# A change to a kernel

A Trainium2 kernel in raw Bass. Each change is traced through the code before it is run; then its result is given, and at the end why.

## The inputs

From the reference program:

~~~python
D_MODEL = 1024
BATCH = 1
SEQ = 256
DEPTH = 2
DEC_BATCH = 8
DEC_SEQ = 4
PAST_LEN = 1024
PAGE_SIZE = 128
HG_HEADS = 4
HG_DIM = 128
HG_WIDTH = HG_HEADS * HG_DIM
SSM_HEADS = 8
SSM_HEAD_DIM = 64
SSM_WIDTH = SSM_HEADS * SSM_HEAD_DIM
SSM_GROUPS = 2
SSM_STATE = 128
SSM_CONV = 4
SSM_CONV_DIM = SSM_WIDTH + 2 * SSM_GROUPS * SSM_STATE
ATT_WINDOWS = (128, 512, 2048)
ATT_DILATIONS = (1, 4, 16)
ATT_N_GROUPS = 3
ATT_HEADS = 4
ATT_HEAD_DIM = 64
ATT_WIDTH = ATT_HEADS * ATT_HEAD_DIM
ATT_KEYS = 128
ATT_BLOCK = 128
ATT_SCALE = ATT_HEAD_DIM ** -0.5
SCAN_CHUNK = 64
OFF_HG = 0
OFF_SSM = OFF_HG + 4 * HG_WIDTH
OFF_ATT = OFF_SSM + SSM_WIDTH + SSM_CONV_DIM + SSM_HEADS
OFF_GATE = OFF_ATT + ATT_N_GROUPS * 3 * ATT_WIDTH
N_IN = OFF_GATE + 3 * D_MODEL
D_FF = 11 * D_MODEL // 4
N_EXPERTS = 8
TOP_K = 2
D_FF_EXPERT = 7 * D_MODEL // 2
N_DENSE = (DEPTH + 1) // 2
N_MOE = DEPTH // 2
EPS = 1e-6
kernel_name = 'hybrid_hgrn2_ssd_dilated_decoder_step'
~~~

The reference program's inputs, by name, type and shape:

~~~text
x_prompt: float32 [1, 256, 1024]
x_sample: float32 [8, 4, 1024]
state_hgrn: float32 [2, 8, 4, 128, 128]
state_ssm: float32 [2, 8, 8, 64, 128]
state_conv: float32 [2, 8, 3, 1024]
cache_kv_w128: float32 [2, 8, 128, 2, 4, 64]
cache_kv_w512: float32 [2, 8, 512, 2, 4, 64]
cache_kv_w2048: float32 [2, 8, 1024, 2, 4, 64]
w_in: float32 [2, 1024, 8968]
mix_norm: float32 [2, 1024]
hgrn_lb_logits: float32 [2, 512]
hgrn_norm: float32 [2, 128]
ssm_conv_w: float32 [2, 4, 1024]
ssm_conv_b: float32 [2, 1024]
ssm_dt_bias: float32 [2, 8]
ssm_a_log: float32 [2, 8]
ssm_d: float32 [2, 8]
ssm_norm: float32 [2, 512]
att_q_norm: float32 [2, 3, 64]
att_k_norm: float32 [2, 3, 64]
w_out_hgrn: float32 [2, 512, 1024]
w_out_ssm: float32 [2, 512, 1024]
w_out_att: float32 [2, 256, 1024]
w_o: float32 [2, 1024, 1024]
ffn_norm: float32 [2, 1024]
w_ffn_up: float32 [1, 1024, 5632]
w_ffn_down: float32 [1, 2816, 1024]
w_router: float32 [1, 1024, 8]
w_moe_up: float32 [1, 8, 1024, 7168]
w_moe_down: float32 [1, 8, 3584, 1024]
~~~

## The kernel

This version passes the check below. Parts that the changes do not touch are left out, as marked.

~~~python
from contextlib import ExitStack
import concourse.bass as bass
from concourse import mybir
F32 = mybir.dt.float32
I32 = mybir.dt.int32
U32 = mybir.dt.uint32
ALU = mybir.AluOpType
ACT = mybir.ActivationFunctionType
AX = mybir.AxisListType
P = 128
D = 1024
KT = D // P
TP, DB, DS = 256, 8, 4
TS = DB * DS
T = TP + TS
DEPTH = 2
HH, SH, AH = 4, 8, 4
AG = 3
CONV = 4
TAIL = CONV - 1
NEXP = 8
FF = 11 * D // 4
FE = 7 * D // 2
EPS = 1e-6
NEG = -1e30
LN_MIN = 1e-19
SCALE = 64 ** -0.5
OFF_SSM = 4 * HH * P
OFF_DT = OFF_SSM + 512 + 1024
OFF_ATT = OFF_DT + SH
N_IN = OFF_ATT + AG * 3 * 256 + 3 * D
BLK = [(0, 128), (128, 128), (256, 32)]
LEVELS = [1, 2, 4, 8, 16, 32, 64, 128]
PADW = TAIL + TP
PADT = PADW + DB * (TAIL + DS)
CW = PADT - TAIL
SLAB = 4096
RING = 3
MRING = 7
NCH = FE // 512
NDT = FF // P
V_MIX, V_FFN, V_CW, V_CB, V_SN, V_HN, V_LB, V_QN, V_KN, V_N = 0, 8, 16, 48, 56, 60, 61, 65, 68, 71
NS_HG, NS_SSM, NS_AG, NS_OUT, NS_WO = 4, 3, 11, 3, 2
NS_MIX = NS_HG + NS_SSM + NS_AG + NS_OUT + NS_WO
NS_DUP, NS_DDN = 11, 8
NS_DENSE = NS_DUP + NS_DDN
PER = dict(
# ... lines 48 to 59 left out
def hybrid_decoder(nc, x_prompt, x_sample, state_hgrn, state_ssm, state_conv, cache_kv_w128, cache_kv_w512,
# ... lines 61 to 66 left out
    with ctx:
        def sb(name, shape, dt=F32):
            return ctx.enter_context(nc.sbuf_tensor(name, shape, dt))
        def sem(name):
            return ctx.enter_context(nc.semaphore(name))
# ... lines 72 to 75 left out
        xT = sb("xT", [P, KT, T])
        hT = sb("hT", [P, KT, T])
        arena = sb("arena", [P, 14720])
        def view(base, at, *shape):
            n = 1
            for s in shape:
                n *= s
            v = base[:, at:at + n]
            if len(shape) == 2:
                v = v.rearrange("p (a b) -> p a b", a=shape[0])
            elif len(shape) == 3:
                v = v.rearrange("p (a b c) -> p a b c", a=shape[0], b=shape[1])
            return v
# ... lines 89 to 96 left out
        G = view(arena, A0, 4, T)
# ... lines 98 to 145 left out
        yrows = view(arena, 0, 3, D)
        htok = view(arena, 0, 3, D)
        Pm = view(arena, 3072, 3, P)
        Pc = view(arena, 3456, 3, P)
        Cm = arena[:, 3840:3840 + T]
        hg = view(arena, 4128, KT, P)
        ex = [arena[:, 5152 + 512 * i:5664 + 512 * i] for i in range(2)]
        hid = [arena[:, 6176 + 512 * i:6688 + 512 * i] for i in range(2)]
        hidT = [view(arena, 7200 + 512 * i, 4, P) for i in range(2)]
        yb = arena[:, 8224:9248]
        lg = view(arena, 9248, 3, NEXP)
        top = view(arena, 9272, 3, NEXP)
        topi = view(arena, 9296, 3, NEXP).bitcast(U32)
        topf = view(arena, 9320, 3, NEXP)
        pick = view(arena, 9344, 2, NEXP)
        chosen = view(arena, 9360, 3, NEXP)
        comb = view(arena, 9384, 3, NEXP)
        rank = view(arena, 9408, 3, NEXP)
        rw = view(arena, 9432, 3, 4)
        chosenT = arena[0:NEXP, 9444:9444 + T]
        placeT = arena[0:NEXP, 9732:9732 + T]
        rcount = arena[0:1, 10020:10024]
        rounds = arena[0:1, 10024:10025].bitcast(I32)
        wr = view(arena, 10032, KT, NEXP)
        assert 12576 + 4 * T <= 14720
        sc = [view(arena, 4608 + 768 * i, 2, 384) for i in range(2)]
        PT = [view(arena, 6144 + 768 * i, 2, 384) for i in range(2)]
# ... lines 173 to 182 left out
        iota = sb("iota", [P, P])
# ... lines 184 to 196 left out
        bank = [ctx.enter_context(nc.psum_tensor(f"bank{i}", [P, 512], F32)) for i in range(8)]
        signals = {name: sem(name) for name in PER}
        raised = dict.fromkeys(PER, 0)
        def at(name, L, k=1):
            return signals[name], L * PER[name] + k
        def up(name):
            raised[name] += 1
            return signals[name], 1
# ... lines 205 to 218 left out
        def job(key, b):
            assert key not in jobs, key
            jobs[key] = (b, fills[b])
            fills[b] += 1
        acc_n = [0]
        def acc_job(key):
            job(key, 5 + acc_n[0] % 3)
            acc_n[0] += 1
        def level_banks(i):
            return (0, 1, 2) if i % 2 == 0 else (3, 4, 2)
        def level_end(L, i):
            return ("lvl", L, i, 0 if i == 7 else 2 if LEVELS[i] < DS else 1)
# ... lines 231 to 324 left out
        def plan_dense(L):
            job(("norm", L, 1), 0)
            for s in range(NS_DUP):
                for t in range(4):
                    acc_job(("up", L, s, t))
            for m in range(KT):
                acc_job(("down", L, m))
# ... lines 332 to 352 left out
        def filled(key):
            b, n = jobs[key]
            return bank_filled[b], n + 1
        def drained(key):
            b, n = jobs[key]
            return bank_drained[b], n + 1
        def psum(key):
            return bank[jobs[key][0]]
        slabs = []
        def rows_slab(w, r0, nr, c0, nc_):
            v = w[r0 * P:(r0 + nr) * P, c0:c0 + nc_].rearrange("(k p) n -> p k n", p=P)
            h = nr // 2
            return [(0, v[:, 0:h, :]), (h * nc_, v[:, h:nr, :])]
# ... lines 366 to 393 left out
        NSLAB = len(slabs)
        def slab(n, nr, w):
            return slot[n % RING][:, 0:nr * w].rearrange("p (k n) -> p k n", k=nr)
        def tail4(v):
            return v.rearrange("p (b i) -> p b i", i=DS)
        def load_rounds(eng):
            eng.wait_ge(rounds_ready, 1)
            return eng.value_load(rounds, min_val=1, max_val=-(-T // P))
        block = ctx.enter_context(nc.Block())
        LOOP = dict(m_sel=1, m_gathered=3, m_hg=2, m_weights=1, m_gu=14, m_exp=7, m_hid=7, m_turned=7, m_hidT=7,
                    m_down=7, m_y=2, m_scattered=8, m_added=8)
        loop_signals = {name: sem(name) for name in LOOP}
        loop_raised = dict.fromkeys(LOOP, 0)
        w_router_in, rounds_ready, rank_moved, dve_loop, chosen_exp, chosen_exped, chosen_ready, places_ready = map(
            sem, ("w_router_in", "rounds_ready", "rank_moved", "dve_loop", "chosen_exp", "chosen_exped",
                  "chosen_ready", "places_ready"))
        NDVE = 5 + 3 * NCH
        def lat(name, it, k):
            return loop_signals[name], (it + 1) * LOOP[name] + k
        def lup(name):
            loop_raised[name] += 1
            return loop_signals[name], 1
        def advance(eng, *names):
            for name in names:
                eng.sem_inc(loop_signals[name], LOOP[name])
# ... lines 419 to 425 left out
        PERSLOT = len(eslabs) // MRING
        def eslot(n):
            return (n + RING) % MRING
        def eslab_in(it, n):
            q = eslot(n)
            before = len(range(q, NSLAB, RING)) if q < RING else 0
            return slab_in[q], 32 * (before + it * PERSLOT + n // MRING + 1)
        def eslab_used(it, n):
            kind, c = eslabs[n]
            if kind == "d":
                return lat("m_down", it, c + 1)
            return lat("m_gu", it, 2 * c + (1 if kind == "g" else 2))
# ... lines 438 to 468 left out
        def _(pool):
            count = [0]
            def step(ins):
                count[0] += 1
                ins.then_inc(pool_order, 1)
                pool.wait_ge(pool_order, count[0])
            def say(ins, name, L, k=1):
                ins.then_inc(*up(name))
                pool.wait_ge(*at(name, L, k))
# ... lines 478 to 538 left out
            cI = hT[:, 3, 0:TS].bitcast(I32)
            gp.iota(cI, pattern=[[1, TS]], base=0, channel_multiplier=0).then_inc(consts_ready, 1)
            def store(dst, src):
                pool.dma_start(dst, src).then_inc(stored, 16)
                stores[0] += 1
            def hst_store(dst, src):
                pool.dma_start(dst, src).then_inc(st_out, 16)
            for L in range(DEPTH):
# ... lines 547 to 639 left out
                for which in range(2):
                    for b in range(DB):
# ... lines 642 to 653 left out
                        c2048 = cache_kv_w2048[L, b].rearrange("(m r) two h d -> m r two (h d)", r=16)
                        pool.dma_start(dst[:, 0, :], c128[:, which, :]).then_inc(k_in[b % 2], 16)
                        pool.dma_start(dst[:, 1:5, :], c512[:, :, which, :]).then_inc(k_in[b % 2], 16)
                        pool.dma_start(dst[0:64, 5:9, :], c2048[:, 0:4, which, :]).then_inc(k_in[b % 2], 16)
                for m in range(KT):
                    pool.wait_ge(*drained(("out", L, 2, m)))
# ... lines 660 to 671 left out
        def _(pe):
# ... lines 673 to 675 left out
            def open_bank(key):
                b, n = jobs[key]
                assert opened[b] == n, key
                opened[b] += 1
                if n > 0:
                    pe.wait_ge(bank_drained[b], n)
                return bank[b]
            def close_bank(ins, key):
                ins.then_inc(bank_filled[jobs[key][0]], 1)
            def put(out, lhsT, rhs, start=True, stop=True):
                return mm(out, lhsT, rhs, start=start, stop=stop, skip_group_check=True)
            def turn(out, in_):
                k, m = in_.shape
                if m == P:
                    return nc.tensor.transpose(out, in_, ident[0:k, 0:k])
                return put(out, in_, ident[0:k, 0:k])
            def take_slab(nr, w):
                n = n_slab[0]
                pe.wait_ge(slab_in[n % RING], 32 * (n // RING + 1))
                return slab(n, nr, w)
            def contract(key, w, c0, nk, src, width=P):
                acc = open_bank(key)
                for k in range(nk):
                    ins = put(acc[0:width, 0:T], w[:, k, c0:c0 + width], src[:, k, :], k == 0, k == nk - 1)
                return ins
            def proj_slab(L, keys, between=None, nk=KT, src=None):
                w = take_slab(nk, P * len(keys))
                for i, key in enumerate(keys):
                    ins = contract(key, w, P * i, nk, hT if src is None else src)
                    close_bank(ins, key)
                    if between is not None and i < len(keys) - 1:
                        between(i)
                n_slab[0] += 1
                if between is not None:
                    between(len(keys) - 1)
            def mean_over_features(L, which):
                acc = open_bank(("norm", L, which))
                pe.wait_ge(*at("x_squared", L, which + 1))
                for k in range(KT):
                    ins = put(acc[:, 0:T], ones[:, :], hT[:, k, :], k == 0, k == KT - 1)
                close_bank(ins, ("norm", L, which))
            def token_rows(key, src, blk, tiles):
                t0, n = BLK[blk]
                acc = open_bank(key)
                for i, m in enumerate(tiles):
                    ins = turn(acc[0:n, P * i:P * i + P], src[:, m, t0:t0 + n])
                close_bank(ins, key)
# ... lines 723 to 788 left out
            def ssd_rows(L):
# ... lines 790 to 810 left out
                for g in range(2):
                    acc = open_bank(("cb", L, g))
                    B, C = xs[:, 4 + g, :], xs[:, 6 + g, :]
# ... lines 814 to 816 left out
            def ssd_head(L, h):
                acc = open_bank(("wdecay", L, h))
                close_bank(put(acc[:, 0:T], sel[:, h, :], dts[0:SH, 2, :]), ("wdecay", L, h))
# ... lines 820 to 868 left out
            def qk_norms(L):
                for g in range(AG):
                    for k in range(4):
                        acc = open_bank(("qk_m", L, g, k))
                        if k == 0:
                            pe.wait_ge(*at("qk_sq", L, g + 1))
                        close_bank(put(acc[:, 0:T], pairs[:, :], qsq[:, k, :]), ("qk_m", L, g, k))
                for g in range(AG):
                    pe.wait_ge(*at("qk_ready", L, g + 1))
                    for b in range(3):
                        token_rows(("kvtok", L, g, b), att, b, range(6 * g + 2, 6 * g + 6))
            def scores(L, n):
                h, tb = n // 2, n % 2
                j, r = h // 2, 64 * (h % 2)
                for k in range(tb + 1):
                    acc = open_bank(("sc", L, n, k))
                    for g in range(AG):
                        ins = put(acc[:, P * g:P * g + P], att[r:r + 64, 6 * g + j, P * tb:P * tb + P],
                                  att[r:r + 64, 6 * g + 2 + j, P * k:P * k + P])
                    close_bank(ins, ("sc", L, n, k))
# ... lines 889 to 1011 left out
                    def between(i):
                        if s < 4 and i % 2 == 1:
                            level(L, 2 * s + i // 2)
                            if 2 * s + i // 2 == 0:
                                level(L, "same")
# ... lines 1017 to 1122 left out
            for k in range(6):
                pe.wait_ge(*drained(("htok", k // 2, k % 2)))
            pe.wait_ge(*drained(("place", 0)))
            pe.wait_ge(*drained(("count", 0)))
            advance(pe, "m_gathered", "m_gu", "m_turned", "m_down", "m_scattered")
            G_, U_, T_, Y_ = (bank[0], bank[1]), (bank[2], bank[3]), bank[4], (bank[5], bank[6])
            sbanks = (7, 4, 0, 1, 2, 3, 7, 4)
            nr = load_rounds(pe)
            with pe.Fori(0, nr) as r:
                with pe.Fori(0, NEXP) as e:
                    it = r * NEXP + e
                    pe.wait_ge(*lat("m_added", it, 0))
                    pe.wait_ge(*lat("m_sel", it, 1))
                    for half in range(2):
                        for i in range(4):
                            m = 4 * half + i
                            for b, (t0, n) in enumerate(BLK):
                                ins = put(bank[half][:, P * i:P * i + P], htok[0:n, b, P * m:P * m + P], Pm[0:n, b, :],
                                          b == 0, b == 2)
                        ins.then_inc(*lup("m_gathered"))
                    for b, (t0, n) in enumerate(BLK):
                        ins = turn(bank[2][:, t0:t0 + n], Pc[0:n, b, :])
                    ins.then_inc(*lup("m_gathered"))
                    for c in range(NCH + 1):
                        if c < NCH:
                            if c == 0:
                                pe.wait_ge(*lat("m_hg", it, 2))
                                pe.wait_ge(*lat("m_weights", it, 1))
                            if c >= 2:
                                pe.wait_ge(*lat("m_hid", it, c - 1))
                            for which, bb in (("g", G_), ("u", U_)):
                                n = eslabs.index((which, c))
                                pe.wait_ge(*eslab_in(it, n))
                                w = slot[eslot(n)].rearrange("p (k n) -> p k n", k=KT)
                                for k in range(KT):
                                    ins = put(bb[c % 2][:, :], hg[:, k, :], w[:, k, :], k == 0, k == KT - 1)
                                ins.then_inc(*lup("m_gu"))
                        if c > 0:
                            d = c - 1
                            pe.wait_ge(*lat("m_hid", it, d + 1))
                            if d > 0:
                                pe.wait_ge(*lat("m_hidT", it, d))
                            for i in range(4):
                                ins = turn(T_[:, P * i:P * i + P], hid[d % 2][:, P * i:P * i + P])
                            ins.then_inc(*lup("m_turned"))
                            n = eslabs.index(("d", d))
                            pe.wait_ge(*eslab_in(it, n))
                            pe.wait_ge(*lat("m_hidT", it, d + 1))
                            w = slot[eslot(n)].rearrange("p (k n) -> p k n", k=4)
                            for i in range(4):
                                for half in range(2):
                                    ins = put(Y_[half][:, :], hidT[d % 2][:, i, :], w[:, i, 512 * half:512 * half + 512],
                                              d == 0 and i == 0, d == NCH - 1 and i == 3)
                            ins.then_inc(*lup("m_down"))
                    pe.wait_ge(*lat("m_y", it, 2))
                    for m, q in enumerate(sbanks):
                        if m >= 6:
                            pe.wait_ge(*lat("m_added", it, m - 5))
                        put(bank[q][:, 0:T], yb[:, P * m:P * m + P], Cm).then_inc(*lup("m_scattered"))
            pe.wait_ge(*lat("m_added", (nr - 1) * NEXP + NEXP - 1, 8))
# ... lines 1183 to 1186 left out
        def _(act):
            count = [0]
            def step(ins):
                count[0] += 1
                ins.then_inc(act_order, 1)
                act.wait_ge(act_order, count[0])
            def say(ins, name, L, k=1):
                ins.then_inc(*up(name))
                act.wait_ge(*at(name, L, k))
            def empty(ins, key):
                ins.then_inc(bank_drained[jobs[key][0]], 1)
                act.wait_ge(*drained(key))
            def fn(out, in_, f, **kw):
                return nc.scalar.activation(out, in_, f, **kw)
            def copy_out(out, key, src):
                act.wait_ge(*filled(key))
                empty(fn(out, src, ACT.Copy), key)
            def features_mean(L, which):
                if L > 0 and which == 0:
                    act.wait_ge(*drained(("down", L - 1, KT - 1)))
# ... lines 1207 to 1216 left out
            def level_decay(L, i):
                act.wait_ge(*at("lvl_dist", L, i + 1))
                w = T if LEVELS[i] <= 16 else TP
                say(fn(dist[:, :, 0:w], dist[:, :, 0:w], ACT.Exp), "lvl_decay", L, i + 1)
# ... lines 1221 to 1266 left out
            def ssd_decays(L, h):
                act.wait_ge(*drained(("wdecay", L, h)))
                w = wb[h % 2]
                step(fn(w[:, 0:384], w[:, 0:384], ACT.Exp))
                say(fn(w[0:TS, 384:416], w[0:TS, 384:416], ACT.Exp), "w_exp", L, h + 1)
# ... lines 1272 to 1396 left out
            def dense(L):
                features_mean(L, 1)
                for s in range(NS_DUP):
                    for t in range(2):
                        key = ("up", L, s, t)
                        if s >= 2:
                            act.wait_ge(*drained(("up", L, s - 2, 2 + t)))
                        act.wait_ge(*filled(key))
                        ins = fn(ffe[s % 2][:, t, :], psum(key)[:, 0:T], ACT.Exp, scale=-1.0)
                        ins.then_inc(up_exp, 1)
                        act.wait_ge(up_exp, 2 * s + t + 1)
# ... lines 1408 to 1441 left out
            advance(act, "m_hg", "m_exp", "m_hidT", "m_y")
            nr = load_rounds(act)
            with act.Fori(0, nr) as r:
                with act.Fori(0, NEXP) as e:
                    it = r * NEXP + e
                    act.wait_ge(*lat("m_gu", it, 0))
                    for half in range(2):
                        act.wait_ge(*lat("m_gathered", it, half + 1))
                        fn(hg[:, 4 * half:4 * half + 4, :].rearrange("p a b -> p (a b)"), bank[half][:, :],
                           ACT.Copy).then_inc(*lup("m_hg"))
                    for c in range(NCH + 1):
                        if c < NCH:
                            act.wait_ge(*lat("m_hid", it, max(c - 1, 0)))
                            act.wait_ge(*lat("m_gu", it, 2 * c + 1))
                            fn(ex[c % 2], bank[c % 2][:, :], ACT.Exp, scale=-1.0).then_inc(*lup("m_exp"))
                        if c > 0:
                            d = c - 1
                            act.wait_ge(*lat("m_turned", it, d + 1))
                            act.wait_ge(*lat("m_down", it, max(d - 1, 0)))
                            fn(hidT[d % 2].rearrange("p a b -> p (a b)"), bank[4][:, :], ACT.Copy
                               ).then_inc(*lup("m_hidT"))
                    act.wait_ge(*lat("m_scattered", it, 0))
                    act.wait_ge(*lat("m_down", it, NCH))
                    for half in range(2):
                        fn(yb[:, 512 * half:512 * half + 512], bank[5 + half][:, :], ACT.Copy).then_inc(*lup("m_y"))
            for b, (t0, n) in enumerate(BLK):
                for k in range(2):
                    key = ("y", b, k)
                    copy_out(yrows[0:n, b, 512 * k:512 * k + 512], key, psum(key)[0:n, :])
        @block.vector
        def _(dve):
            count = [0]
            ve = nc.vector
            def step(ins):
                count[0] += 1
                ins.then_inc(dve_order, 1)
                dve.wait_ge(dve_order, count[0])
            def say(ins, name, L, k=1):
                ins.then_inc(*up(name))
                dve.wait_ge(*at(name, L, k))
            def empty(ins, key):
                ins.then_inc(bank_drained[jobs[key][0]], 1)
                dve.wait_ge(*drained(key))
            def tt(out, a, b, op):
                return ve.tensor_tensor(out, a, b, op)
            def sigmoid_of_exp(v):
                step(ve.tensor_scalar(v, v, 1.0, None, ALU.add))
                step(ve.reciprocal(v, v))
            def normalise(L, which):
                dve.wait_ge(*at("rstd_ready", L, which + 1))
                v = V_MIX if which == 0 else V_FFN
                for m in range(KT):
                    ins = ve.scalar_tensor_tensor(hT[:, m, :], xT[:, m, :], vecs[:, L, v + m:v + m + 1], rstd,
                                                  ALU.mult, ALU.mult)
                    if m < KT - 1:
                        step(ins)
                    else:
                        say(ins, "h_ready", L, which + 1)
# ... lines 1500 to 1593 left out
            def gate_tiles(L, s):
                a, b = max(4 * s, 18), min(4 * s + 4, 42)
                dve.wait_ge(*drained(("proj", L, 28 + b - 1)))
                for t in range(b - a):
                    dve.wait_ge(*drained(("proj", L, 28 + a + t)))
                sigmoid_of_exp(gates[:, a - 18:b - 18, :])
# ... lines 1600 to 1670 left out
            def ssd_head(L, h):
                key = ("wdecay", L, h)
                dve.wait_ge(*filled(key))
                w, a = wb[h % 2], psum(key)
                if h == 0:
                    dve.wait_ge(*drained(("tokc", L)))
                step(ve.tensor_scalar(w[:, 0:TP], a[:, 0:TP], tokc[:, 0, 0, h:h + 1], 0.0, ALU.subtract, ALU.min))
                step(ve.tensor_scalar(w[:, TP:384], a[:, P:TP], tokc[:, 1, 0, h:h + 1], 0.0, ALU.subtract, ALU.min))
                empty(ve.tensor_scalar(w[0:TS, 384:416], a[0:TS, TP:T], tokc[0:TS, 2, 0, h:h + 1], 0.0,
                                       ALU.subtract, ALU.min), key)
            def ssd_y(L, j):
                key = ("ssm_y", L, j)
                dve.wait_ge(*filled(key))
                empty(ve.scalar_tensor_tensor(yT[:, j, :], xs[:, j, :], dskip[:, L, j:j + 1], psum(key)[:, 0:T],
                                              ALU.mult, ALU.add), key)
# ... lines 1686 to 1887 left out
            for b, (t0, n) in enumerate(BLK):
# ... lines 1889 to 1899 left out
                for i in range(2):
                    step(ve.tensor_scalar(pick[0:n, i, :], iota[0:n, 0:NEXP], topf[0:n, b, i:i + 1], None, ALU.is_equal))
                step(tt(chosen[0:n, b, :], pick[0:n, 0, :], pick[0:n, 1, :], ALU.add))
                step(ve.tensor_scalar(comb[0:n, b, :], pick[0:n, 0, :], p1, None, ALU.mult))
                ins = ve.scalar_tensor_tensor(comb[0:n, b, :], pick[0:n, 1, :], p2, comb[0:n, b, :], ALU.mult, ALU.add)
# ... lines 1905 to 1919 left out
            step(ve.tensor_copy(rank[:, 0:2, :].rearrange("p b e -> p (b e)"), psum(key)[:, 0:16]))
            empty(ve.tensor_copy(rank[0:TS, 2, :], psum(key)[0:TS, 16:24]), key)
            key = ("count", 0)
            dve.wait_ge(*filled(key))
            empty(ve.tensor_reduce(rcount[:, 0:1], psum(key)[0:1, 0:NEXP], AX.X, ALU.max), key)
            step(ve.tensor_scalar(rcount[:, 1:2], rcount[:, 0:1], float(P), 1.0, ALU.is_gt, ALU.add))
            step(ve.tensor_scalar(rcount[:, 2:3], rcount[:, 0:1], 2.0 * P, None, ALU.is_gt))
            step(tt(rcount[:, 3:4], rcount[:, 1:2], rcount[:, 2:3], ALU.add))
            ins = ve.tensor_copy(rounds, rcount[:, 3:4])
            ins.then_inc(rounds_ready, 1)
            dve.wait_ge(rounds_ready, 1)
            advance(dve, "m_sel", "m_weights", "m_hid", "m_added")
            dve.sem_inc(dve_loop, NDVE)
            nr = load_rounds(dve)
            with dve.Fori(0, nr) as r:
                with dve.Fori(0, NEXP) as e:
                    it = r * NEXP + e
                    order = [0]
                    def lstep(ins):
                        order[0] += 1
                        ins.then_inc(dve_loop, 1)
                        dve.wait_ge(dve_loop, (it + 1) * NDVE + order[0])
                    dve.wait_ge(*lat("m_gathered", it, 0))
                    for b, (t0, n) in enumerate(BLK):
                        lstep(ve.tensor_scalar(Pm[0:n, b, :], iota[0:n, :], rank[0:n, b, bass.ds(e, 1)], None,
                                               ALU.is_equal))
                    for b, (t0, n) in enumerate(BLK):
                        ins = ve.tensor_scalar(Pc[0:n, b, :], Pm[0:n, b, :], comb[0:n, b, bass.ds(e, 1)], None, ALU.mult)
                        if b < 2:
                            lstep(ins)
                        else:
                            ins.then_inc(*lup("m_sel"))
                            dve.wait_ge(*lat("m_sel", it, 1))
                    dve.wait_ge(*lat("m_scattered", it, 0))
                    dve.wait_ge(*lat("m_gathered", it, 3))
                    ve.tensor_copy(Cm, bank[2][:, 0:T]).then_inc(*lup("m_weights"))
                    for c in range(NCH):
                        x = ex[c % 2]
                        dve.wait_ge(*lat("m_exp", it, c + 1))
                        lstep(ve.tensor_scalar(x, x, 1.0, None, ALU.add))
                        lstep(ve.reciprocal(x, x))
                        lstep(tt(x, x, bank[c % 2][:, :], ALU.mult))
                        dve.wait_ge(*lat("m_turned", it, max(c - 1, 0)))
                        dve.wait_ge(*lat("m_gu", it, 2 * c + 2))
                        tt(hid[c % 2], x, bank[2 + c % 2][:, :], ALU.mult).then_inc(*lup("m_hid"))
                    for m, q in enumerate((7, 4, 0, 1, 2, 3, 7, 4)):
                        dve.wait_ge(*lat("m_scattered", it, m + 1))
                        tt(xT[:, m, :], xT[:, m, :], bank[q][:, 0:T], ALU.add).then_inc(*lup("m_added"))
                    assert order[0] == NDVE, order
                dve.wait_ge(*lat("m_added", r * NEXP + NEXP - 1, 8))
                for b, (t0, n) in enumerate(BLK):
                    ve.tensor_scalar(rank[0:n, b, :], rank[0:n, b, :], float(-P), None, ALU.add
# ... lines 1972 to 1975 left out
_INS = ['x_prompt', 'x_sample', 'state_hgrn', 'state_ssm', 'state_conv', 'cache_kv_w128', 'cache_kv_w512',
# ... lines 1977 to 1979 left out
_OUTS = [(1, 256, 1024), (8, 4, 1024), (2, 1, 4, 128, 128), (2, 1, 8, 64, 128), (2, 1, 3, 1024),
# ... lines 1981 to 1983 left out
def kernel(**inputs):
# ... lines 1985 to 1990 left out
    for name in _INS:
        a = _np.ascontiguousarray(inputs[name])
        arrays[f"in_{name}_dram"] = a
        args.append(nc.dram_tensor(f"in_{name}_dram", a.shape, _mybir.dt.from_np(a.dtype), kind="ExternalInput").ap())
    for i, shape in enumerate(_OUTS):
        args.append(nc.dram_tensor(f"out_{i}_dram", shape, _mybir.dt.float32, kind="ExternalOutput").ap())
# ... lines 1997 to 2000 left out
~~~

## The check

Each version is built for the chip and then run in the instruction-level simulator with its race detector on. The run must end, and the outputs must be finite and agree with the reference within bounds. A version can fail by a data race, a semaphore race, a deadlock, NaN or inf, wrong values, a read of memory that it has not written, or a refusal by the build. The simulator fills memory that was never written with NaN and refuses most reads of bytes that still belong to an earlier tile. The race detector takes semaphore waits and drains, with what follows from them, as order. Queue order serves between TensorE's matmuls and transposes, except in the row-tile case below; on another engine it does not order a compute instruction's write after an earlier compute instruction's read, whatever the distance. It also counts as data races, when nothing orders them, two engines on one PSUM bank and 32-partition quadrant, reads included; two matmuls from different row tiles of one tiling mode into one bank and quadrant; and two Pool instructions in which different Q7 cores both read or both write the same 16 partitions, the cores being counted from each operand's start partition. A wait on an engine's compute instruction covers its earlier compute instructions. Most reads of SBUF or PSUM bytes last written under another tensor's name are refused, padding included.

## Change 1, to the kernel above

~~~diff
--- before.py
+++ after.py
@@ -37,6 +37,7 @@
 SLAB = 4096
 RING = 3
 MRING = 7
+CAP = 96
 NCH = FE // 512
 NDT = FF // P
 V_MIX, V_FFN, V_CW, V_CB, V_SN, V_HN, V_LB, V_QN, V_KN, V_N = 0, 8, 16, 48, 56, 60, 61, 65, 68, 71
@@ -145,27 +146,26 @@
         qsq = view(arena, 12576, 4, T)
         yrows = view(arena, 0, 3, D)
         htok = view(arena, 0, 3, D)
-        Pm = view(arena, 3072, 3, P)
-        Pc = view(arena, 3456, 3, P)
-        Cm = arena[:, 3840:3840 + T]
-        hg = view(arena, 4128, KT, P)
-        ex = [arena[:, 5152 + 512 * i:5664 + 512 * i] for i in range(2)]
-        hid = [arena[:, 6176 + 512 * i:6688 + 512 * i] for i in range(2)]
-        hidT = [view(arena, 7200 + 512 * i, 4, P) for i in range(2)]
-        yb = arena[:, 8224:9248]
+        Pm = view(arena, 3072, 3, CAP)
+        Pc = view(arena, 3456, 3, CAP)
+        Cm = arena[0:CAP, 3840:3840 + T]
+        hg = view(arena, 4128, KT, CAP)
+        ex = [view(arena, 5152 + 512 * i, 4, CAP) for i in range(2)]
+        hid = [view(arena, 6176 + 512 * i, 4, CAP) for i in range(2)]
+        yb = arena[0:CAP, 8224:9248]
         lg = view(arena, 9248, 3, NEXP)
         top = view(arena, 9272, 3, NEXP)
         topi = view(arena, 9296, 3, NEXP).bitcast(U32)
         topf = view(arena, 9320, 3, NEXP)
         pick = view(arena, 9344, 2, NEXP)
         chosen = view(arena, 9360, 3, NEXP)
-        comb = view(arena, 9384, 3, NEXP)
-        rank = view(arena, 9408, 3, NEXP)
-        rw = view(arena, 9432, 3, 4)
-        chosenT = arena[0:NEXP, 9444:9444 + T]
-        placeT = arena[0:NEXP, 9732:9732 + T]
-        rcount = arena[0:1, 10020:10024]
-        rounds = arena[0:1, 10024:10025].bitcast(I32)
+        comb = view(arena, 9384, 3, NEXP + 1)
+        rank = view(arena, 9412, 3, NEXP + 1)
+        rw = view(arena, 9440, 3, 4)
+        chosenT = arena[0:NEXP, 9452:9452 + T]
+        placeT = arena[0:NEXP, 9740:9740 + T]
+        rcount = arena[0:1, 10028:10032]
+        rounds = arena[0:1, 10096:10097].bitcast(I32)
         wr = view(arena, 10032, KT, NEXP)
         assert 12576 + 4 * T <= 14720
         sc = [view(arena, 4608 + 768 * i, 2, 384) for i in range(2)]
@@ -398,16 +398,17 @@
             return v.rearrange("p (b i) -> p b i", i=DS)
         def load_rounds(eng):
             eng.wait_ge(rounds_ready, 1)
-            return eng.value_load(rounds, min_val=1, max_val=-(-T // P))
+            return eng.value_load(rounds, min_val=1, max_val=-(-T // CAP))
         block = ctx.enter_context(nc.Block())
-        LOOP = dict(m_sel=1, m_gathered=3, m_hg=2, m_weights=1, m_gu=14, m_exp=7, m_hid=7, m_turned=7, m_hidT=7,
-                    m_down=7, m_y=2, m_scattered=8, m_added=8)
+        LOOP = dict(m_sel=1, m_gathered=2, m_hg=2, m_turned=1, m_weights=1, m_scattered=8, m_added=8,
+                    m_gu=14, m_exp=7, m_hid=7, m_down=7, m_y=2)
         loop_signals = {name: sem(name) for name in LOOP}
         loop_raised = dict.fromkeys(LOOP, 0)
         w_router_in, rounds_ready, rank_moved, dve_loop, chosen_exp, chosen_exped, chosen_ready, places_ready = map(
             sem, ("w_router_in", "rounds_ready", "rank_moved", "dve_loop", "chosen_exp", "chosen_exped",
                   "chosen_ready", "places_ready"))
-        NDVE = 5 + 3 * NCH
+        NSEL = 5
+        NDVE = NSEL + 3 * NCH
         def lat(name, it, k):
             return loop_signals[name], (it + 1) * LOOP[name] + k
         def lup(name):
@@ -1125,61 +1126,77 @@
             pe.wait_ge(*drained(("place", 0)))
             pe.wait_ge(*drained(("count", 0)))
             advance(pe, "m_gathered", "m_gu", "m_turned", "m_down", "m_scattered")
-            G_, U_, T_, Y_ = (bank[0], bank[1]), (bank[2], bank[3]), bank[4], (bank[5], bank[6])
-            sbanks = (7, 4, 0, 1, 2, 3, 7, 4)
+            gate_bank, up_bank, y_bank = (0, 1), (2, 3), (4, 5)
             nr = load_rounds(pe)
+            def gather(gi, after, count):
+                pe.wait_ge(*lat("m_sel", gi, 1))
+                for w in after:
+                    pe.wait_ge(*w)
+                for half in range(2):
+                    for i in range(4):
+                        m = 4 * half + i
+                        for b, (t0, n) in enumerate(BLK):
+                            ins = put(bank[6 + half][:, CAP * i:CAP * i + CAP], htok[0:n, b, P * m:P * m + P],
+                                      Pm[0:n, b, :], b == 0, b == 2)
+                    ins.then_inc(loop_signals["m_gathered"], 1)
+                    if count:
+                        loop_raised["m_gathered"] += 1
+            def scatter(gi, count):
+                pe.wait_ge(*lat("m_weights", gi, 1))
+                for m in range(KT):
+                    if m >= 2:
+                        pe.wait_ge(*lat("m_added", gi, m - 1))
+                    ins = put(bank[6 + m % 2][:, 0:T], yb[:, P * m:P * m + P], Cm)
+                    ins.then_inc(loop_signals["m_scattered"], 1)
+                    if count:
+                        loop_raised["m_scattered"] += 1
             with pe.Fori(0, nr) as r:
+                gi = r * (NEXP + 1)
+                pe.wait_ge(*lat("m_added", gi - 1, 8))
+                gather(gi, (), False)
                 with pe.Fori(0, NEXP) as e:
                     it = r * NEXP + e
-                    pe.wait_ge(*lat("m_added", it, 0))
-                    pe.wait_ge(*lat("m_sel", it, 1))
-                    for half in range(2):
-                        for i in range(4):
-                            m = 4 * half + i
-                            for b, (t0, n) in enumerate(BLK):
-                                ins = put(bank[half][:, P * i:P * i + P], htok[0:n, b, P * m:P * m + P], Pm[0:n, b, :],
-                                          b == 0, b == 2)
-                        ins.then_inc(*lup("m_gathered"))
-                    for b, (t0, n) in enumerate(BLK):
-                        ins = turn(bank[2][:, t0:t0 + n], Pc[0:n, b, :])
-                    ins.then_inc(*lup("m_gathered"))
+                    gi = r * (NEXP + 1) + e
                     for c in range(NCH + 1):
                         if c < NCH:
                             if c == 0:
-                                pe.wait_ge(*lat("m_hg", it, 2))
-                                pe.wait_ge(*lat("m_weights", it, 1))
-                            if c >= 2:
-                                pe.wait_ge(*lat("m_hid", it, c - 1))
-                            for which, bb in (("g", G_), ("u", U_)):
+                                pe.wait_ge(*lat("m_hg", gi, 2))
+                            pe.wait_ge(*lat("m_hid", it, max(c - 1, 0)))
+                            for which, bb in (("g", gate_bank), ("u", up_bank)):
                                 n = eslabs.index((which, c))
                                 pe.wait_ge(*eslab_in(it, n))
                                 w = slot[eslot(n)].rearrange("p (k n) -> p k n", k=KT)
-                                for k in range(KT):
-                                    ins = put(bb[c % 2][:, :], hg[:, k, :], w[:, k, :], k == 0, k == KT - 1)
+                                for i in range(4):
+                                    for k in range(KT):
+                                        ins = put(bank[bb[c % 2]][:, CAP * i:CAP * i + CAP],
+                                                  w[:, k, P * i:P * i + P], hg[:, k, :], k == 0, k == KT - 1)
                                 ins.then_inc(*lup("m_gu"))
-                        if c > 0:
+                        if c == 0:
+                            scatter(gi, True)
+                            pe.wait_ge(*lat("m_added", gi, 7))
+                            for b, (t0, n) in enumerate(BLK):
+                                ins = turn(bank[6][0:CAP, t0:t0 + n], Pc[0:n, b, :])
+                            ins.then_inc(*lup("m_turned"))
+                            pe.wait_ge(*lat("m_y", it, 0))
+                        else:
                             d = c - 1
-                            pe.wait_ge(*lat("m_hid", it, d + 1))
-                            if d > 0:
-                                pe.wait_ge(*lat("m_hidT", it, d))
-                            for i in range(4):
-                                ins = turn(T_[:, P * i:P * i + P], hid[d % 2][:, P * i:P * i + P])
-                            ins.then_inc(*lup("m_turned"))
+                            if c == NCH:
+                                gather(gi + 1, (lat("m_weights", gi + 1, 1), lat("m_added", gi, 8)), True)
                             n = eslabs.index(("d", d))
                             pe.wait_ge(*eslab_in(it, n))
-                            pe.wait_ge(*lat("m_hidT", it, d + 1))
+                            pe.wait_ge(*lat("m_hid", it, d + 1))
                             w = slot[eslot(n)].rearrange("p (k n) -> p k n", k=4)
                             for i in range(4):
                                 for half in range(2):
-                                    ins = put(Y_[half][:, :], hidT[d % 2][:, i, :], w[:, i, 512 * half:512 * half + 512],
-                                              d == 0 and i == 0, d == NCH - 1 and i == 3)
+                                    ins = put(bank[y_bank[half]][0:CAP, :], hid[d % 2][:, i, :],
+                                              w[:, i, 512 * half:512 * half + 512], d == 0 and i == 0,
+                                              d == NCH - 1 and i == 3)
                             ins.then_inc(*lup("m_down"))
-                    pe.wait_ge(*lat("m_y", it, 2))
-                    for m, q in enumerate(sbanks):
-                        if m >= 6:
-                            pe.wait_ge(*lat("m_added", it, m - 5))
-                        put(bank[q][:, 0:T], yb[:, P * m:P * m + P], Cm).then_inc(*lup("m_scattered"))
-            pe.wait_ge(*lat("m_added", (nr - 1) * NEXP + NEXP - 1, 8))
+                pe.wait_ge(*lat("m_y", r * NEXP + NEXP - 1, 2))
+                gi = r * (NEXP + 1) + NEXP
+                pe.wait_ge(*lat("m_hg", gi, 2))
+                scatter(gi, False)
+            pe.wait_ge(*lat("m_added", (nr - 1) * (NEXP + 1) + NEXP, 8))
             for b in range(3):
                 for k in range(2):
                     token_rows(("y", b, k), xT, b, range(4 * k, 4 * k + 4))
@@ -1439,31 +1456,31 @@
                 ins = fn(rw[0:n, b, 0:1], rw[0:n, b, 0:1], ACT.Exp)
                 ins.then_inc(chosen_exped, 1)
                 act.wait_ge(chosen_exped, b + 1)
-            advance(act, "m_hg", "m_exp", "m_hidT", "m_y")
+            advance(act, "m_hg", "m_exp", "m_y")
             nr = load_rounds(act)
             with act.Fori(0, nr) as r:
+                for half in range(2):
+                    act.wait_ge(*lat("m_gathered", r * (NEXP + 1), half + 1))
+                    fn(hg[:, 4 * half:4 * half + 4, :], bank[6 + half][:, 0:4 * CAP].rearrange("p (a b) -> p a b", a=4),
+                       ACT.Copy).then_inc(loop_signals["m_hg"], 1)
                 with act.Fori(0, NEXP) as e:
                     it = r * NEXP + e
-                    act.wait_ge(*lat("m_gu", it, 0))
+                    gi = r * (NEXP + 1) + e
+                    for c in range(NCH):
+                        act.wait_ge(*lat("m_hid", it, max(c - 1, 0)))
+                        act.wait_ge(*lat("m_gu", it, 2 * c + 1))
+                        fn(ex[c % 2], bank[c % 2][:, 0:4 * CAP].rearrange("p (a b) -> p a b", a=4), ACT.Exp,
+                           scale=-1.0).then_inc(*lup("m_exp"))
+                    act.wait_ge(*lat("m_gu", it, 2 * NCH))
                     for half in range(2):
-                        act.wait_ge(*lat("m_gathered", it, half + 1))
-                        fn(hg[:, 4 * half:4 * half + 4, :].rearrange("p a b -> p (a b)"), bank[half][:, :],
+                        act.wait_ge(*lat("m_gathered", gi + 1, half + 1))
+                        fn(hg[:, 4 * half:4 * half + 4, :],
+                           bank[6 + half][:, 0:4 * CAP].rearrange("p (a b) -> p a b", a=4),
                            ACT.Copy).then_inc(*lup("m_hg"))
-                    for c in range(NCH + 1):
-                        if c < NCH:
-                            act.wait_ge(*lat("m_hid", it, max(c - 1, 0)))
-                            act.wait_ge(*lat("m_gu", it, 2 * c + 1))
-                            fn(ex[c % 2], bank[c % 2][:, :], ACT.Exp, scale=-1.0).then_inc(*lup("m_exp"))
-                        if c > 0:
-                            d = c - 1
-                            act.wait_ge(*lat("m_turned", it, d + 1))
-                            act.wait_ge(*lat("m_down", it, max(d - 1, 0)))
-                            fn(hidT[d % 2].rearrange("p a b -> p (a b)"), bank[4][:, :], ACT.Copy
-                               ).then_inc(*lup("m_hidT"))
-                    act.wait_ge(*lat("m_scattered", it, 0))
+                    act.wait_ge(*lat("m_scattered", gi, 8))
                     act.wait_ge(*lat("m_down", it, NCH))
                     for half in range(2):
-                        fn(yb[:, 512 * half:512 * half + 512], bank[5 + half][:, :], ACT.Copy).then_inc(*lup("m_y"))
+                        fn(yb[:, 512 * half:512 * half + 512], bank[4 + half][0:CAP, :], ACT.Copy).then_inc(*lup("m_y"))
             for b, (t0, n) in enumerate(BLK):
                 for k in range(2):
                     key = ("y", b, k)
@@ -1900,8 +1917,8 @@
                 for i in range(2):
                     step(ve.tensor_scalar(pick[0:n, i, :], iota[0:n, 0:NEXP], topf[0:n, b, i:i + 1], None, ALU.is_equal))
                 step(tt(chosen[0:n, b, :], pick[0:n, 0, :], pick[0:n, 1, :], ALU.add))
-                step(ve.tensor_scalar(comb[0:n, b, :], pick[0:n, 0, :], p1, None, ALU.mult))
-                ins = ve.scalar_tensor_tensor(comb[0:n, b, :], pick[0:n, 1, :], p2, comb[0:n, b, :], ALU.mult, ALU.add)
+                step(ve.tensor_scalar(comb[0:n, b, 0:NEXP], pick[0:n, 0, :], p1, None, ALU.mult))
+                ins = ve.scalar_tensor_tensor(comb[0:n, b, 0:NEXP], pick[0:n, 1, :], p2, comb[0:n, b, 0:NEXP], ALU.mult, ALU.add)
                 if b < 2:
                     step(ins)
                 else:
@@ -1917,58 +1934,85 @@
             dve.wait_ge(places_ready, 1)
             key = ("place", 0)
             dve.wait_ge(*filled(key))
-            step(ve.tensor_copy(rank[:, 0:2, :].rearrange("p b e -> p (b e)"), psum(key)[:, 0:16]))
-            empty(ve.tensor_copy(rank[0:TS, 2, :], psum(key)[0:TS, 16:24]), key)
+            step(ve.tensor_copy(rank[:, 0:2, 0:NEXP], psum(key)[:, 0:16].rearrange("p (b e) -> p b e", b=2)))
+            empty(ve.tensor_copy(rank[0:TS, 2, 0:NEXP], psum(key)[0:TS, 16:24]), key)
+            for b, (t0, n) in enumerate(BLK):
+                step(ve.memset(rank[0:n, b, NEXP:NEXP + 1], -1.0))
+                step(ve.memset(comb[0:n, b, NEXP:NEXP + 1], 0.0))
             key = ("count", 0)
             dve.wait_ge(*filled(key))
             empty(ve.tensor_reduce(rcount[:, 0:1], psum(key)[0:1, 0:NEXP], AX.X, ALU.max), key)
-            step(ve.tensor_scalar(rcount[:, 1:2], rcount[:, 0:1], float(P), 1.0, ALU.is_gt, ALU.add))
-            step(ve.tensor_scalar(rcount[:, 2:3], rcount[:, 0:1], 2.0 * P, None, ALU.is_gt))
+            step(ve.tensor_scalar(rcount[:, 1:2], rcount[:, 0:1], float(CAP), 1.0, ALU.is_gt, ALU.add))
+            step(ve.tensor_scalar(rcount[:, 2:3], rcount[:, 0:1], 2.0 * CAP, None, ALU.is_gt))
             step(tt(rcount[:, 3:4], rcount[:, 1:2], rcount[:, 2:3], ALU.add))
             ins = ve.tensor_copy(rounds, rcount[:, 3:4])
             ins.then_inc(rounds_ready, 1)
             dve.wait_ge(rounds_ready, 1)
             advance(dve, "m_sel", "m_weights", "m_hid", "m_added")
-            dve.sem_inc(dve_loop, NDVE)
             nr = load_rounds(dve)
+            def select(gi, it, e, base, count):
+                order = [0]
+                def lstep(ins):
+                    order[0] += 1
+                    ins.then_inc(dve_loop, 1)
+                    dve.wait_ge(dve_loop, base + order[0])
+                dve.wait_ge(*lat("m_gathered", gi - 1, 2))
+                dve.wait_ge(*lat("m_turned", it, 1))
+                for b, (t0, n) in enumerate(BLK):
+                    lstep(ve.tensor_scalar(Pm[0:n, b, :], iota[0:n, 0:CAP], rank[0:n, b, bass.ds(e, 1)], None,
+                                           ALU.is_equal))
+                for b, (t0, n) in enumerate(BLK):
+                    ins = ve.tensor_scalar(Pc[0:n, b, :], Pm[0:n, b, :], comb[0:n, b, bass.ds(e, 1)], None, ALU.mult)
+                    if b < 2:
+                        lstep(ins)
+                ins.then_inc(loop_signals["m_sel"], 1)
+                if count:
+                    loop_raised["m_sel"] += 1
+            def add_scattered(gi, count):
+                for m in range(KT):
+                    dve.wait_ge(*lat("m_scattered", gi, m + 1))
+                    tt(xT[:, m, :], xT[:, m, :], bank[6 + m % 2][:, 0:T], ALU.add).then_inc(loop_signals["m_added"], 1)
+                    if count:
+                        loop_raised["m_added"] += 1
             with dve.Fori(0, nr) as r:
+                start = r * (NEXP * NDVE + NSEL + 1)
+                gi = r * (NEXP + 1)
+                select(gi, r * NEXP - 1, 0, start, False)
+                ins = ve.memset(yb, 0.0)
+                ins.then_inc(dve_loop, 1)
+                dve.wait_ge(dve_loop, start + NSEL + 1)
+                ve.memset(Cm, 0.0).then_inc(loop_signals["m_weights"], 1)
                 with dve.Fori(0, NEXP) as e:
                     it = r * NEXP + e
+                    gi = r * (NEXP + 1) + e
                     order = [0]
+                    base = r * (NEXP * NDVE + NSEL + 1) + NSEL + 1 + e * NDVE
                     def lstep(ins):
                         order[0] += 1
                         ins.then_inc(dve_loop, 1)
-                        dve.wait_ge(dve_loop, (it + 1) * NDVE + order[0])
-                    dve.wait_ge(*lat("m_gathered", it, 0))
-                    for b, (t0, n) in enumerate(BLK):
-                        lstep(ve.tensor_scalar(Pm[0:n, b, :], iota[0:n, :], rank[0:n, b, bass.ds(e, 1)], None,
-                                               ALU.is_equal))
-                    for b, (t0, n) in enumerate(BLK):
-                        ins = ve.tensor_scalar(Pc[0:n, b, :], Pm[0:n, b, :], comb[0:n, b, bass.ds(e, 1)], None, ALU.mult)
-                        if b < 2:
-                            lstep(ins)
-                        else:
-                            ins.then_inc(*lup("m_sel"))
-                            dve.wait_ge(*lat("m_sel", it, 1))
-                    dve.wait_ge(*lat("m_scattered", it, 0))
-                    dve.wait_ge(*lat("m_gathered", it, 3))
-                    ve.tensor_copy(Cm, bank[2][:, 0:T]).then_inc(*lup("m_weights"))
+                        dve.wait_ge(dve_loop, base + order[0])
+                    add_scattered(gi, True)
+                    dve.wait_ge(*lat("m_turned", it, 1))
+                    ve.tensor_copy(Cm, bank[6][0:CAP, 0:T]).then_inc(*lup("m_weights"))
                     for c in range(NCH):
+                        if c == NCH - 1:
+                            select(gi + 1, it, e + 1, base + order[0], True)
+                            order[0] += NSEL
                         x = ex[c % 2]
                         dve.wait_ge(*lat("m_exp", it, c + 1))
                         lstep(ve.tensor_scalar(x, x, 1.0, None, ALU.add))
                         lstep(ve.reciprocal(x, x))
-                        lstep(tt(x, x, bank[c % 2][:, :], ALU.mult))
-                        dve.wait_ge(*lat("m_turned", it, max(c - 1, 0)))
+                        lstep(tt(x, x, bank[c % 2][:, 0:4 * CAP].rearrange("p (a b) -> p a b", a=4), ALU.mult))
+                        dve.wait_ge(*lat("m_down", it, max(c - 1, 0)))
                         dve.wait_ge(*lat("m_gu", it, 2 * c + 2))
-                        tt(hid[c % 2], x, bank[2 + c % 2][:, :], ALU.mult).then_inc(*lup("m_hid"))
-                    for m, q in enumerate((7, 4, 0, 1, 2, 3, 7, 4)):
-                        dve.wait_ge(*lat("m_scattered", it, m + 1))
-                        tt(xT[:, m, :], xT[:, m, :], bank[q][:, 0:T], ALU.add).then_inc(*lup("m_added"))
+                        tt(hid[c % 2], x, bank[2 + c % 2][:, 0:4 * CAP].rearrange("p (a b) -> p a b", a=4), ALU.mult
+                           ).then_inc(*lup("m_hid"))
                     assert order[0] == NDVE, order
-                dve.wait_ge(*lat("m_added", r * NEXP + NEXP - 1, 8))
+                gi = r * (NEXP + 1) + NEXP
+                add_scattered(gi, False)
+                dve.wait_ge(*lat("m_added", gi, 8))
                 for b, (t0, n) in enumerate(BLK):
-                    ve.tensor_scalar(rank[0:n, b, :], rank[0:n, b, :], float(-P), None, ALU.add
+                    ve.tensor_scalar(rank[0:n, b, :], rank[0:n, b, :], float(-CAP), None, ALU.add
                                      ).then_inc(rank_moved, 1)
                 dve.wait_ge(rank_moved, r * 3 + 3)
         assert raised == {k: DEPTH * v for k, v in PER.items()}, {k: v for k, v in raised.items() if v != DEPTH * PER[k]}
~~~

### Trace

1. Hunks in order.
 - `CAP = 96` is added.
 - The arena views `Pm`, `Pc`, `Cm`, `hg`, `ex`, `hid`, `yb` shrink to 96 slots and `hidT` goes. `comb` and `rank` gain a ninth column, and the small views after them move, `rounds` to 10096.
 - `load_rounds` takes its maximum from CAP. `LOOP` is rewritten (m_gathered 2, m_turned 1, no m_hidT) and `NSEL` is added.
 - PE loop: gather, scatter and the turn use banks 6 and 7, gate and up stay in 0-3, y is in 4-5. The scatter of one expert moves into the next expert's c == 0, and a ninth step is added per round.
 - ACT loop: a first `hg` copy per round, the exps, the next `hg` copy, then `yb`.
 - DVE: `comb` and `rank` get their ninth column, the loop gains `select`, `add_scattered` and memsets of `yb` and `Cm`, and `dve_loop` is rebased.

2. Do the arena views collide? `comb` is 9384..9411, `rank` 9412..9439 (27 of 28), `rw` 9440..9452, `chosenT` 9452..9740, `placeT` 9740..10028, `rcount` 10028..10032, `wr` 10032..10096, `rounds` 10096. These are disjoint. Whether an unprinted view covers 10096 at that time is in left-out lines.

3. Are the new matmul shapes consistent? Gate: lhsT `w[:, k, P*i:P*i+P]` is [128,128] and rhs `hg[:, k, :]` is [128,96], so the output is [128,96] at columns 96i, 384 in all. Down: lhsT `hid[d % 2][:, i, :]` is [128,96], rhs is 512 wide, and the output is [96,512], one bank. The four gate groups in a bank run one after the other. A later start clears the written-bits but keeps data, as the Trainium skill's PSUM page says, so finished groups survive. The turn's three blocks are single matmuls on disjoint columns. Shapes hold.

4. Do the semaphore counts agree with `LOOP`? Per 9-step round, m_sel rises 9 times (1 before the loop, 8 in it), m_gathered 18, m_hg 18, m_weights 9 (the `Cm` memset plus 8), m_scattered and m_added 72. That matches `gi = r*9 + e`. Per expert, m_turned is 1, m_gu 14, m_exp, m_hid and m_down 7, m_y 2, on `it`. The `count` flags record one trace each, so `loop_raised` equals `LOOP`. At r = 0, `lat("m_added", -1, 8)` is 8, `lat("m_gathered", -1, 2)` is 2 and `lat("m_turned", -1, 1)` is 1, all met by `advance`.

5. Is `dve_loop` consistent without its initial increment? NDVE = 5 + 21 = 26. The first select reaches start+5 and the `yb` memset start+6. The expert base is start+6+26e. Six chunks reach 18, the select adds 5 to make 23, and the last chunk ends at 26. The round total 8*26+6 equals the multiplier in `start`. Consistent.

6. Do banks 0-3 and `ex`/`hid` hold? At chunk c PE waits m_hid c-1, so chunk c-2 has left bank c%2. ACT waits the same before rewriting `ex[c % 2]`. DVE rewrites `hid[c % 2]` after m_down c-1, which is down d = c-2. For c = 6, m_down 5 covers d = 4, the same buffer. All hold.

7. Do banks 6 and 7 hold? Scatter at e follows `lat("m_hg", gi, 2)`, so ACT has read the gather. Scatter m waits m_added m-1 before reusing its bank. The turn into bank 6 waits m_added 7, the add of m = 6. The next gather waits m_weights of gi+1, when DVE has read bank 6, and m_added 8. No bank race appears.

8. Does anything deadlock at c == 7? PE waits m_sel of gi+1. DVE issues that select after hid 5, which needs m_down 4 and m_gu 12, both issued by PE before. Select itself needs m_gathered of gi and m_turned of it, also earlier. DVE then needs m_exp 7, which ACT issues before waiting for the next gather. ACT's `yb` waits m_scattered 8 of gi, from c == 0. The chain moves.

9. `Pm`, `Pc` and `Cm`: select waits `m_gathered` of the prior step and `m_turned` of the expert, so PE has read both views. `Cm` is rewritten after all 8 m_scattered. The ninth rank column, -1 then -97, never matches iota, and its comb column is 0. Closed.

10. Who writes `yb` and what does its reader wait for? There are two writers. At the round start DVE runs `ve.memset(yb, 0.0)`, waits `start + NSEL + 1`, then the `Cm` memset raises m_weights. PE's scatter at e = 0 waits `lat("m_weights", gi, 1)`, so that first read is covered.

11. Next, e = 1, r = 0 (it = 1, gi = 1). The `yb` data comes from ACT at e = 0: `fn(yb[...], bank[4 + half][0:CAP, :], ACT.Copy).then_inc(*lup("m_y"))`, raising m_y to 3 and 4. PE's waits before reading it: `lat("m_hg", 1, 2)`, `lat("m_hid", 1, 0)`, two `eslab_in`, then in scatter `lat("m_weights", 1, 1)`. The wait `lat("m_y", it, 0)` = 4 stands after the scatter and the turn.

12. Does another wait carry it? ACT's order at e = 0 is exps, `hg` copies (m_hg), waits on m_scattered and m_down, then `yb`. So m_hg of gi = 1 comes before the `yb` copies and covers only ACT's earlier work. m_hid 14 is DVE's last hid of e = 0, which rests on m_exp 7, before `yb` too. m_weights of gi = 1 is DVE's `Cm` copy at the start of e = 0. The slab semaphores count weight DMAs whose reuse conditions in `eslab_used` are m_gu and m_down, both raised by PE.

13. Could the waits inside the scatter help? From m = 2 PE waits m_added 1, from DVE's `add_scattered` at the start of e = 1. DVE's latest word from ACT there is still m_exp of e = 0. ACT's next signal after `yb` is m_exp at e = 1, and PE waits for nothing built on it before the scatter. So `put(bank[6 + m % 2][:, 0:T], yb[:, ...], Cm)` on PE and ACT's write of `yb` are unordered.

14. The round's last scatter is preceded by `pe.wait_ge(*lat("m_y", r * NEXP + NEXP - 1, 2))`, so it is ordered. Within the loop, experts 1 to 7 lack that. The reverse direction is covered by ACT's `m_scattered` wait. In time the 64 gate and up matmuls may well let ACT finish first, so values could come out right, but the detector counts waits, not elapsed time.

15. Weighing: the unordered write and read of `yb` exists on every schedule from the second expert on. No build refusal, deadlock or counter mismatch was found ahead of it. The forecast is a data race between ACT's copy into `yb` and PE's scatter read.

Verdict before the run: it fails with a data race (chance of passing: 4 in 100).

### Result

The version failed with a data race.

~~~text
RaceCondition: Single-core race (core 0)
READ(arena) without proper synchronization with prior op WRITE(arena) which is Activation instruction #518, but this READ is only synchronized with Activation instructions through #517.
Prior Instruction I-8782 : ACT Activation wait:S[m_down]>=R[Activation_tmp_8779] out=[dt.float32@arena_set+8224:[[14720, 96], [1, 512]]] in=[dt.float32@bank4_set:[[512, 96], [1, 512]], 0, 1, 0] func=ActivationFunctionType.Copy  update:S[m_y]++1
Current Instruction I-6498 :  PE Matmult wait:S[m_weights]>=R[PE_tmp_6495] out=[dt.float32@bank6_set:[[512, 128], [1, 288]]] in=[dt.float32@arena_set+3840:[[14720, 96], [1, 288]], dt.float32@arena_set+8224:[[14720, 96], [1, 128]]] start_tensor_calc=True stop_tensor_calc=True tile_size=(128, 128) tile_position=(0, 0)  update:S[m_scattered]++1
~~~

## Trying a fix

Steps 11 to 13 found it: I-8782 is ACT's `yb` copy (arena+8224, from bank4), I-6498 PE's scatter read, which waits on `m_weights` and covers Activation only through #517. `lat("m_y", it, 0)` must precede `scatter(gi, True)`; the ninth scatter already has its wait.

~~~diff
--- before.py
+++ after.py
@@ -1173,4 +1173,5 @@
                                 ins.then_inc(*lup("m_gu"))
                         if c == 0:
+                            pe.wait_ge(*lat("m_y", it, 0))
                             scatter(gi, True)
                             pe.wait_ge(*lat("m_added", gi, 7))
@@ -1178,5 +1179,4 @@
                                 ins = turn(bank[6][0:CAP, t0:t0 + n], Pc[0:n, b, :])
                             ins.then_inc(*lup("m_turned"))
-                            pe.wait_ge(*lat("m_y", it, 0))
                         else:
                             d = c - 1
~~~

The count, 2 * (it + 1), is met by `advance` at it = 0 and afterwards by both `yb` copies of the preceding expert. Those copies need only `m_scattered`, `m_down` and the next gather, all issued earlier by PE, so no cycle arises. The moved wait still precedes the first down matmul into banks 4 and 5. No count changes. The remaining risk is a hidden fault in later experts, the ninth step or a second round. Chance of passing: 91 in 100.

The patched version passed the check.

The run confirms the patch under the check; the patched version was not run on a chip. It cures the fault: PE now waits for both `yb` copies before `scatter(gi, True)`. Whether the run reached a second round is not printed. One correction to the forecast: the `yb` copies do not "need only" those signals; ACT's earlier `act.wait_ge(*lat("m_hid", it, max(c - 1, 0)))` also needs DVE.

## Why change 1 failed

The deciding rule comes from the check: semaphore waits, with what follows from them, give the order between engines. The Trainium skill's overview likewise says engines run in parallel and synchronize only through semaphores. In the kernel before change 1, `pe.wait_ge(*lat("m_y", it, 2))` stood directly before the scatter. Change 1 put the loop's scatter ahead of its `m_y` wait, so a chip could scatter stale `yb`; the failing version was not run there.

The trace in hindsight. Steps 10 to 12 decided it and hold. Step 13's conclusion stands, but `m_exp` is only DVE's latest direct word from ACT: PE raises `m_scattered` at e = 1 after its wait on `m_hg`, so DVE's wait on it also covers the `hg` copies, which still come before the `yb` copies. The message bears out step 12: PE's last covered ACT instruction comes directly before the first `yb` copy, so it is likely the second `hg` copy.

Step 2 left open whether an unprinted view covers 10096. The patched version keeps that placement and passes, so it does no harm under this check. Step 14's remark that ACT may finish first is a guess, which no run shows. The runs showed no second fault.

To carry over. When a change moves a consumer, for instance into the next loop trip, check that a wait that covers its producer, directly or through other waits, still stands ahead of the consumer. An earlier signal from the same engine does not cover that engine's work after that signal.
